# A change to a kernel

A Trainium2 kernel in raw Bass. Each change is traced through the code before it is run; then its result is given, and at the end why.

## The inputs

From the reference program:

~~~python
D_MODEL = 1024
BATCH = 1
SEQ = 256
DEPTH = 1
HEAD_DIM = 64
D_MIX = D_MODEL
GDN_HEADS = (D_MIX // 2) // HEAD_DIM
GDN_WIDTH = GDN_HEADS * HEAD_DIM
SWA_Q_HEADS = (D_MIX - GDN_WIDTH) // HEAD_DIM
SWA_KV_HEADS = 2
SWA_GROUP = SWA_Q_HEADS // SWA_KV_HEADS
SWA_WIDTH = SWA_Q_HEADS * HEAD_DIM
SWA_KV_WIDTH = SWA_KV_HEADS * HEAD_DIM
WINDOW = 128
CONV_WIDTH = 4
CHUNK = 64
D_FF = ((8 * D_MODEL // 3 + 255) // 256) * 256
PROJ_WIDTH = 4 * GDN_WIDTH + 2 * GDN_HEADS + SWA_WIDTH + 2 * SWA_KV_WIDTH
EPS = 1e-6
DEPTH_2 = 2
N_MIXERS = 2
N_HEADS = 16
HEAD_DIM_2 = D_MODEL // N_HEADS
CONV_WIDTH_2 = 3
BRANCHES = ((128, 1), (512, 4), (2048, 16))
NUM_BUCKETS = 32
MAX_DISTANCE = 2048
D_FF_2 = ((8 * D_MODEL // 3 + 255) // 256) * 256
NEG_INF = -1e30
_drawn_inputs = setup_inputs
def setup_inputs(seed=0):
    out = dict(first_inputs(seed))
    for name, value in second_inputs(seed + 1).items():
        if name != "x":
            out[name + "_2"] = value
    return out
def setup_inputs(seed=0):
    import zlib
    import numpy as np
    out = dict(_drawn_inputs(seed))
    spreads = {}
    factors = {'q_norm_w': 3.393, 'k_norm_w': 3.835, 'rel_bias_2': 3.025, 'sinks': 6.881}
    for name, (base, spread) in spreads.items():
        noise = np.random.default_rng([zlib.crc32(name.encode()), seed]).standard_normal(out[name].shape)
        drawn = base * np.exp(spread * noise) if base else spread * noise
        out[name] = __import__('jax').numpy.asarray(drawn.astype(out[name].dtype))
    for name, factor in factors.items():
        out[name] = (out[name] * factor).astype(out[name].dtype)
    return out
~~~

## The kernel

This version passes the check below. Parts that the changes do not touch are left out, as marked.

~~~python
from contextlib import ExitStack
import numpy as np
import concourse.bass as bass
from concourse import mybir
F32, F32R = mybir.dt.float32, mybir.dt.float32r
ALU, ACT, AX = mybir.AluOpType, mybir.ActivationFunctionType, mybir.AxisListType
# ... lines 7 to 12 stand in the diff
JF = FF // 256
HD = 64
EPS = 1e-6
# ... lines 16 to 25 stand in the diff
FFN_BASE = [15, 64, 113]
CONV_BASE, CONV_OUT = 48, 60
QKV_BASE, ATT_OUT = 97, 109
N_WEIGHTS = 146
MOD_START = (0, 8, 16, 20, 24)
MOD_COLS = (0, 2048, 4096, 5120)
MOD_TOTAL = MOD_START[-1]
LOOP_W = 14
# ... lines 34 to 42 left out
LOADS = [(kind, n, ROW_OF[kind, GATES_LAST.get(n, n) if kind == "w" else n])
# ... lines 44 to 54 left out
    at, n = {}, 0
    for w in range(FFN_BASE[0]):
        n += 1
        at[w] = n
# ... lines 59 to 78 left out
    at = {w: w % 3 for w in range(FFN_BASE[0])}
# ... lines 80 to 87 left out
SLOT = slots()
# ... lines 89 to 93 left out
    out, at = {}, 0
# ... lines 95 to 98 left out
C_AT, N_CONST = columns(CONSTS)
# ... lines 100 to 107 left out
class Semaphores:
    def __init__(self, new):
# ... lines 110 to 112 left out
        self.rows_summed = new("rows_summed")
# ... lines 114 to 118 left out
        self.consts_loaded = new("consts_loaded")
# ... lines 120 to 125 left out
        self.pool_zeroed = new("pool_zeroed")
# ... lines 127 to 130 left out
        self.dve_step = new("dve_step")
# ... lines 132 to 181 left out
        self.big_read_dve = new("big_read_dve")
        self.big_read_act = new("big_read_act")
        self.d_shifted = new("d_shifted")
# ... lines 185 to 191 stand in the diff
        self.p_ready = new("p_ready")
# ... lines 193 to 198 stand in the diff
        self.s_ready = new("s_ready")
        self.s_copied = new("s_copied")
# ... lines 201 to 218 left out
        self.scores_biased = new("scores_biased")
        self.negmax_ready = new("negmax_ready")
        self.exp_ready = new("exp_ready")
# ... lines 222 to 226 left out
        self.pv_lo = new("pv_lo")
# ... lines 228 to 231 left out
        self.cu_ready = new("cu_ready")
# ... lines 233 to 240 left out
def build(nc, stream, x_in, consts_in, vectors_in, gab_in, t5_onehot, t5_log, rel_bias, out):
    t5_scratch = nc.dram_tensor("t5_scratch", (16, 384), F32, kind="Internal")
    with ExitStack() as ctx:
# ... lines 244 to 246 left out
        def sb(name, shape, dt=F32, stack=ctx):
            return stack.enter_context(nc.sbuf_tensor(name, shape, dt))
# ... lines 249 to 271 left out
        soft = sb("soft", [P, 6, 8])
# ... lines 273 to 275 left out
        h_hi, h_lo = normed(0)
# ... lines 277 to 282 left out
        ident, tri, future, headsel, ones = (const(n) for n in ("ident", "tri", "future", "headsel", "ones"))
        level_mask = [consts[:, C_AT["levels"][0] + P * i:C_AT["levels"][0] + P * (i + 1)] for i in range(NEXP + 1)]
        with ExitStack() as one:
            def p1(name, shape, dt=F32):
                return sb(name, shape, dt, one)
            kqb = p1("keys_queries", [P, 12, T])
# ... lines 289 to 292 left out
            AT, X, qkT, XT = (p1(n, [P, 4, 4 * P]) for n in ("AT", "X_inv", "qkT", "XT"))
            inv_b = p1("inv_b", [P, 4 * 4 * P])
            inv_p = p1("inv_p", [P, 4 * 4 * P])
            qs = p1("qs", [P, 4, T])
# ... lines 297 to 302 stand in the diff
            gt = p1("gate_tmp", [P, 8, TT * 8])
            beta, g, Gs, coefk, coefq = (p1(n, [P, TT * 8]) for n in ("beta", "g", "Gs", "coefk", "coefq"))
            kds = p1("kds", [P, 2, 8])
            hs = p1("head_stat", [P, 3, TT * 16])
# ... lines 307 to 310 left out
        sc1 = nt[:, 0:6, :].rearrange("p a b -> p (a b)").rearrange("p (h c) -> p h c", h=4)
        eg = pT1[:, :, :].rearrange("p a b -> p (a b)")[:, 0:512].rearrange("p (a b) -> p a b", a=4)
        flat = lambda b: b.rearrange("p a b -> p (a b)")
# ... lines 314 to 323 left out
        vT = inv_p[:, 0:1024].rearrange("p (a b) -> p a b", a=4)
        pad = inv_p[:, 1024:1024 + 2 * 259].rearrange("p (a b) -> p a b", a=2)
        cacc = XT[:, 0, :]
        u0, vn, r1 = inv_b[:, 0:512], inv_b[:, 512:1024], inv_b[:, 1024:1536]
# ... lines 328 to 335 stand in the diff
        w_hi2 = sb("w_hi2", [P, 2, BLOCK], F32R)
        w_lo2 = sb("w_lo2", [P, 2, BLOCK], F32R)
# ... lines 338 to 342 left out
        cu = sb("cu_pad", [P, 2, T + 2])
# ... lines 344 to 352 left out
        A = [acc[:, 512 * i:512 * (i + 1)] for i in range(4)]
        B = [ctx.enter_context(nc.psum_tensor(f"bank{i}", [P, 512], F32)) for i in range(4, 8)]
        STAT = B[2]
        mod_bank = [STAT, B[3], B[2], B[3]]
        conv_banks = [[b[:, :] for b in B[0:3]], A[0:3]]
        Bs = [b[:, :] for b in B]
# ... lines 359 to 369 stand in the diff
        def pair_of(tiles, w):
            pair = tiles[SLOT[w] // 3][:, 0:2, :].rearrange("p two c -> p (two c)")
            return pair.rearrange("p (k two c) -> p k two c", k=KD, two=2)
# ... lines 373 to 390 left out
        block = ctx.enter_context(nc.Block())
        @block.sync
        def _(sp):
            def load(i):
                if i >= RING:
                    kind, n, _ = LOADS[i - RING]
# ... lines 397 to 426 left out
        @block.gpsimd
        def _(pool):
# ... lines 429 to 434 stand in the diff
            pool.wait_ge(s.masks_loaded, 16)
            pool.wait_ge(s.head_rms, 1)
            for gi in range(4):
                rk = hs[:, 2, 16 * (gi // 2):16 * (gi // 2) + 8].rearrange("p (i two) -> p i two", two=2)[:, :, gi % 2]
# ... lines 439 to 441 left out
            pool.wait_ge(s.t5_stored, 16)
            for gi in range(4):
# ... lines 444 to 459 stand in the diff
            pool.memset(cu[:, :, 0:2], 0.0).then_inc(s.pool_zeroed, 1)
            pool.wait_ge(s.tables_loaded, 32)
        @block.scalar
        def _(act):
            steps = [0]
            def link(ins):
                steps[0] += 1
                ins.then_inc(s.act_step, 1)
                act.wait_ge(s.act_step, steps[0])
            act.dma_start(vec[:, :], vectors_in).then_inc(s.vectors_loaded, 16)
            act.dma_start(consts[:, 0:N_FIRST], consts_in[:, 0:N_FIRST]).then_inc(s.consts_loaded, 16)
# ... lines 471 to 474 left out
            def hi(w):
# ... lines 476 to 479 left out
                act.activation(high_of(w), raw_of(r), ACT.Copy).then_inc(s.hi_ready, 1)
# ... lines 481 to 488 left out
            def root(n):
                act.wait_ge(s.inv_ready, n + 1)
                act.activation(rms[:, :], inv[:, :], ACT.Sqrt).then_inc(s.rms_ready, 1)
                if n in (2, 4):
                    act.wait_ge(s.rstd_ready, ROWED.index(n) + 1)
                    act.activation(rrow[:, :], B[3][:, 256:512], ACT.Copy).then_inc(s.row_copied, 1)
# ... lines 495 to 533 left out
            for w in range(6):
# ... lines 535 to 546 left out
                if w == 2:
                    act.wait_ge(s.gate_dve, 1)
                    act.activation(gt[:, 1, :], gt[:, 0, :], ACT.Exp).then_inc(s.gate_exp, 1)
                    act.activation(gt[:, 3, :], gt[:, 2, :], ACT.Exp).then_inc(s.gate_exp, 1)
                    act.activation(gt[:, 4, 0:8], vecs("a_log"), ACT.Exp).then_inc(s.gate_exp, 1)
                    act.wait_ge(s.gate_dve, 2)
                    act.activation(gt[:, 5, :], gt[:, 7, :], ACT.Ln).then_inc(s.gate_exp, 1)
            two = lambda b: b.rearrange("p (a b) -> p a b", a=2)
            def window_queries(w):
                act.wait_ge(s.block_used, w + 1)
                act.activation(qs[:, 2 * (w - 6):2 * (w - 6) + 2, :], two(A[w % 4]), ACT.Copy).then_inc(s.proj_evac, 1)
                act.activation(head_sq[w - 2], A[w % 4], ACT.Square).then_inc(s.head_squared, 1)
            def gates(w):
                act.wait_ge(s.block_used, w + 1)
                act.activation(zT[:, 2 * (w - 9):2 * (w - 9) + 2, :], two(A[w % 4]), ACT.Copy).then_inc(s.proj_evac, 1)
# ... lines 562 to 569 left out
            act.activation(kds[:, 1, :], kds[:, 0, :], ACT.Exp).then_inc(s.decay_act, 1)
            hi(10)
            act.wait_ge(s.block_used, 9)
            act.activation(ks[:, :], A[0][:, 0:256], ACT.Copy).then_inc(s.proj_evac, 1)
            act.activation(swa_vT, A[0][:, 256:512], ACT.Copy).then_inc(s.proj_evac, 1)
            act.activation(head_sq[6][:, 0:256], A[0][:, 0:256], ACT.Square).then_inc(s.head_squared, 1)
            act.wait_ge(s.big_ready, BIG_INDEX["eg"] + 1)
            act.activation(eg.rearrange("p a b -> p (a b)"), big("eg")[:, :], ACT.Exp).then_inc(s.big_read_act, 1)
            hi(11)
            for gi in range(4):
                act.wait_ge(s.d_shifted, gi + 1)
                act.activation(DT[:, gi, :], DT[:, gi, :], ACT.Exp).then_inc(s.d_ready, 1)
# ... lines 582 to 585 left out
            act.wait_ge(s.v_transposed, 1)
            act.activation(vs[:, :, :].rearrange("p t c -> p (t c)"), A[3][:, 0:T], ACT.Copy).then_inc(s.v_ready, 1)
# ... lines 588 to 601 stand in the diff
                for hh in range(4):
                    act.wait_ge(s.ptrans_ready, 4 * a + hh + 1)
                    act.activation(pT[:, hh, :], bank[hh][:, 0:384], ACT.Copy).then_inc(s.ptrans_copied, 1)
# ... lines 605 to 635 stand in the diff
            act.activation(zT[:, :, :], zT[:, :, :], ACT.Silu).then_inc(s.gates_ready, 1)
            act.wait_ge(s.o0_ready, 1)
            for par in range(2):
                rows = slice(64 * par, 64 * par + 64)
                act.activation(oT[rows, :, 0:P], B[2 + par][rows, :].rearrange("p (a b) -> p a b", a=4), ACT.Copy).then_inc(s.o_copied, 1)
            act.wait_ge(s.vn_ready, 1)
            act.activation(vn, B[0][:, :], ACT.Copy).then_inc(s.vn_copied, 1)
            act.wait_ge(s.o1_ready, 1)
            for par in range(2):
                rows = slice(64 * par, 64 * par + 64)
                act.activation(oT[rows, :, P:T], B[par][rows, :].rearrange("p (a b) -> p a b", a=4), ACT.Copy).then_inc(s.o_copied, 1)
# ... lines 647 to 650 left out
            for i in range(2):
                act.wait_ge(s.o_gated, i + 1)
                act.activation(h_hi[:, 2 * i:2 * i + 2, :], oT[:, 2 * i:2 * i + 2, :], ACT.Copy).then_inc(s.o_hi_done, 1)
# ... lines 654 to 662 left out
            def hid_high(f, j):
                act.wait_ge(s.ht_ready, JF * f + j + 1)
                act.activation(hid_parts(j)[0].rearrange("p a b -> p (a b)"), B[2][:, :], ACT.Copy).then_inc(s.hid_hi_ready, 1)
            def spread(f, half):
                act.wait_ge(s.bc_ready, f + half + 1)
                act.activation(along[:, 512 * half:512 * half + 512], B[3][:, :], ACT.Copy).then_inc(s.bc_copied, 1)
            def square_piece(n, i, c, t):
# ... lines 670 to 672 left out
                act.activation(sg, xt[:, t, 512 * c:512 * c + 512], ACT.Square,
                               accum_out=piece_sums[:, t, c:c + 1]).then_inc(s.piece_squared, 1)
# ... lines 675 to 764 left out
        def _(dve):
            steps = [0]
            def link(ins):
                steps[0] += 1
                ins.then_inc(s.dve_step, 1)
                dve.wait_ge(s.dve_step, steps[0])
            def lo(w):
                dve.wait_ge(s.hi_ready, w)
                dve.tensor_tensor(low_of(w), raw_of(weight_load(w)), high_of(w), ALU.subtract).then_inc(s.lo_ready, 1)
            def accumulate(m):
                r = mod_load(m)
                part = max(i for i in range(4) if MOD_START[i] <= m)
                k = m - MOD_START[part]
                mod_acc = mod_accs[part]
                dve.wait_ge(raw_landed[r % RING], 16 * (r // RING + 1))
                if k:
                    dve.wait_ge(s.mod_accumulated, m - MOD_START[1])
                if part < 2:
                    if k == 0:
                        dve.tensor_scalar(mod_acc, raw[:, r % RING, :], c_act[:, 0:1], None, ALU.mult).then_inc(s.mod_accumulated, 1)
                    else:
                        dve.scalar_tensor_tensor(out=mod_acc, in0=raw[:, r % RING, :], scalar=c_act[:, k:k + 1],
                                                 in1=mod_acc, op0=ALU.mult, op1=ALU.add).then_inc(s.mod_accumulated, 1)
                    return
                lower, upper = raw[:, r % RING, 0:BLOCK // 2], raw[:, r % RING, BLOCK // 2:]
                if k == 0:
                    link(dve.tensor_scalar(mod_acc, lower, c_act[:, 0:1], None, ALU.mult))
                else:
                    link(dve.scalar_tensor_tensor(out=mod_acc, in0=lower, scalar=c_act[:, 2 * k:2 * k + 1],
                                                  in1=mod_acc, op0=ALU.mult, op1=ALU.add))
                dve.scalar_tensor_tensor(out=mod_acc, in0=upper, scalar=c_act[:, 2 * k + 1:2 * k + 2],
                                         in1=mod_acc, op0=ALU.mult, op1=ALU.add).then_inc(s.mod_accumulated, 1)
# ... lines 797 to 860 left out
            def first_lows(quarters):
                r = weight_load(0)
                for q in quarters:
                    part = slice(2 * q, 2 * q + 2)
# ... lines 865 to 946 left out
            two = lambda b: b[:, :].rearrange("p (a b) -> p a b", a=2)
            four = lambda b: b.rearrange("p (i c) -> p i c", i=4)
# ... lines 949 to 979 left out
            def decay(gi):
                t, par = gi // 2, gi % 2
# ... lines 982 to 986 left out
                dve.tensor_tensor(four(DT[:, gi, :]), four(DT[:, gi, :]), future.unsqueeze(1).broadcast_to([P, 4, P]),
                                  ALU.add).then_inc(s.d_shifted, 1)
# ... lines 989 to 997 left out
            dve.reciprocal(ss[:, 1, :], ss[:, 0, :]).then_inc(s.head_inv, 1)
# ... lines 999 to 1001 left out
            wait_big("sk")
            dve.wait_ge(s.proj_evac, 3)
            big_read("sk", dve.scalar_tensor_tensor(out=ks[:, :], in0=ks[:, :], scalar=vecs("kn_w"), in1=big("sk")[:, 0:256],
                                                    op0=ALU.mult, op1=ALU.mult))
            for i, name in enumerate(("sq01", "sq23")):
                wait_big(name)
                big_read(name, dve.scalar_tensor_tensor(out=qs[:, 2 * i:2 * i + 2, :], in0=qs[:, 2 * i:2 * i + 2, :],
                                                        scalar=qk_w[:, :], in1=two(big(name)), op0=ALU.mult, op1=ALU.mult))
            for gi in range(4):
                dve.wait_ge(s.x_masked, gi + 1)
# ... lines 1012 to 1017 stand in the diff
                        head = 2 * a + hh // 2 + 4 * (hh % 2)
                        ins = dve.scalar_tensor_tensor(out=sc[:, hh, :], in0=const("alibi"), scalar=2.0 ** -(head + 1),
                                                       in1=bank[hh][:, 0:384], op0=ALU.mult, op1=ALU.add)
                    else:
                        ins = dve.tensor_tensor(sc[:, hh, :], t5[:, 4 * (a - 2) + hh, :], bank[hh][:, 0:384], ALU.add)
# ... lines 1023 to 1077 stand in the diff
                        next_w += 1
# ... lines 1079 to 1084 stand in the diff
            v4 = lambda ap, par: ap.rearrange("p (i two e) -> p i two e", two=2, e=HD)[:, :, par, :]
            for par in range(2):
                dve.tensor_tensor(v4(r1, par), v4(vb[:, 1, :], par), B[par][:, 0:256].rearrange("p (i e) -> p i e", e=HD),
                                  ALU.subtract).then_inc(s.r_done, 1)
# ... lines 1089 to 1093 left out
            dve.reciprocal(os_[:, 1, :], os_[:, 0, :]).then_inc(s.o_inv, 1)
# ... lines 1095 to 1101 left out
            for i in range(2):
                dve.wait_ge(s.o_hi_done, i + 1)
                dve.tensor_tensor(h_lo[:, 2 * i:2 * i + 2, :], oT[:, 2 * i:2 * i + 2, :], h_hi[:, 2 * i:2 * i + 2, :],
                                  ALU.subtract).then_inc(s.o_lo_done, 1)
# ... lines 1106 to 1114 left out
            def add_piece(r, i, c, t, last):
# ... lines 1116 to 1120 left out
                bank = acc_of[r][2 * c + t]
# ... lines 1122 to 1129 left out
            def turn(n, last):
                def low(k):
                    dve.wait_ge(s.h_hi_ready, 8 * n + 2 * (k // 2) + 2)
                    high, low = normed(n)
# ... lines 1134 to 1156 left out
            def hid_low(f, j):
                high, low = hid_parts(j)
                dve.wait_ge(s.hid_hi_ready, JF * f + j + 1)
                dve.tensor_tensor(low.rearrange("p a b -> p (a b)"), B[2][:, :], high.rearrange("p a b -> p (a b)"),
                                  ALU.subtract).then_inc(s.hid_lo_ready, 1)
            def ffn(f, following):
# ... lines 1163 to 1183 left out
                    if j:
                        hid_low(f, j)
                if following:
# ... lines 1187 to 1193 stand in the diff
                    lo(w + 2)
                    lo(w + 3)
                    dve.wait_ge(s.row_copied, 1)
# ... lines 1197 to 1203 left out
                dve.tensor_tensor(cu_in, two(c_sb), two(conv_banks[i % 2][2]), ALU.mult).then_inc(s.cu_ready, 1)
# ... lines 1205 to 1219 left out
                dve.tensor_tensor(o_lo[:, 2 * i:2 * i + 2, :], yb, o_hi[:, 2 * i:2 * i + 2, :], ALU.subtract).then_inc(s.by_lo, 1)
# ... lines 1221 to 1277 left out
        def _(pe):
            def mm(o, l, r, start, stop):
                return pe.matmul(o, l, r, start=start, stop=stop, skip_group_check=True)
# ... lines 1281 to 1335 left out
            def token_rows(w, oh_, ol_, k0, banks, order=BY_FEATURES, first=False, r=None, halfway=None, before_last=None):
                pe.wait_ge(s.lo_ready, w + 1)
                for i, (c, t) in enumerate(order):
# ... lines 1339 to 1343 left out
                    bank = banks[2 * c + t] if SLOT[w] == 2 else banks[2 * c + t].rearrange("p (a b) -> p a b", a=2)
# ... lines 1345 to 1374 left out
            two = lambda b: b[:, :].rearrange("p (a b) -> p a b", a=2)
# ... lines 1376 to 1538 left out
            rows("sk", sat, (4,))
            rows("sq01", sat, (0, 1))
            rows("sq23", sat, (2, 3))
# ... lines 1542 to 1556 stand in the diff
            def values(a, bank, pT, v, out=None):
                out = bank[0] if out is None else out
                if a > 2:
                    pe.wait_ge(s.pv_lo, a)
                elif a == 2:
                    pe.wait_ge(s.v_scaled, TT)
                for hh in range(4):
                    pe.wait_ge(s.ptrans_copied, 4 * a + hh + 1)
                    o = out[64 * (hh % 2):64 * (hh % 2) + 64, 256 * (hh // 2):256 * (hh // 2) + 256]
                    mm(o[:, 0:P], v(0, hh), pT[:, hh, 256:384], True, True)
                    mm(o[:, P:T], v(0, hh), pT[:, hh, 0:P], True, False)
                    ins = mm(o[:, P:T], v(1, hh), pT[:, hh, P:2 * P], False, True)
                ins.then_inc(s.pv_ready, 1)
            swa_q = lambda a: (lambda i: qs[:, 2 * a + i, :])
            swa_k = lambda i: ks[:, :]
            swa_v = lambda t, hh: vs[:, t, 64 * (hh % 2):64 * (hh % 2) + 64]
# ... lines 1573 to 1576 left out
            for gi in range(4):
                if gi < 3:
                    before(f"tr{gi}")
                else:
                    pe.wait_ge(s.x_copied, 1)
                pe.wait_ge(s.xt_ready, gi + 1)
# ... lines 1583 to 1625 stand in the diff
                ins = mm(B[0][:, e], inv_of(h, 0), vb[:, 0, e], True, True)
            ins.then_inc(s.u_ready, 1)
            pe.wait_ge(s.pv_lo, 2)
            row_block(W_OUT, h_hi, h_lo, 4, first=True, tiles=range(0, 3))
            pe.wait_ge(s.u_copied, 1)
            for h in range(8):
                r = slice(64 * (h % 2), 64 * (h % 2) + 64)
# ... lines 1633 to 1639 stand in the diff
            ins.then_inc(s.o0_ready, 1)
            pe.wait_ge(s.s_copied, 1)
            for par in range(2):
# ... lines 1643 to 1686 left out
            def gate_up(f, j, t, after_two=None):
                w, n = gate_block(f, j), 2 * f + 1
                wh, wl = pair_of((w_hi, w_hi2), w), pair_of((w_lo, w_lo2), w)
                high, low = normed(n)
# ... lines 1691 to 1694 left out
                tok, bank = slice(P * t, P * t + P), two(B[t])
# ... lines 1696 to 1835 left out
def lay_out(v):
# ... lines 1837 to 1867 left out
    for _, kind, n in STREAM_ORDER:
# ... lines 1869 to 1871 left out
        part = max(i for i in range(4) if MOD_START[i] <= n)
        k, at = n - MOD_START[part], MOD_COLS[part]
# ... lines 1874 to 1914 left out
~~~

## The check

Each version is built for the chip and then run in the instruction-level simulator with its race detector on. The run must end, and the outputs must be finite and agree with the reference within bounds. A version can fail by a data race, a semaphore race, a deadlock, NaN or inf, wrong values, a read of memory that it has not written, or a refusal by the build. The simulator fills memory that was never written with NaN and refuses most reads of bytes that still belong to an earlier tile.

## Change 1, to the kernel above

~~~diff
--- before.py
+++ after.py
@@ -7,6 +7,7 @@
 P = 128
 T = 256
 TT = T // P
+HALF = P // 2
 D = 1024
 KD = D // P
 FF = 2816
@@ -16,10 +17,9 @@
 BIG = 1e30
 BLOCK = 2048
 RING = 3
-PER_LEVEL = (1, 1, 2, 1, 2, 1)
-OUTPUT_BLOCKS = 6
+PER_LEVEL = (0, 1, 0, 1, 1, 1)
+OUTPUT_BLOCKS = 10
 WARM_NORM1 = 6
-EXPS_FIRST = 3
 H_SHIFT, H_ROOM = (32, 0, 32, 0, 32, 0), 96
 NEXP = 6
 W_IN, W_OUT = 0, 11
@@ -185,7 +185,6 @@
         self.d_ready = new("d_ready")
         self.d_normed = new("d_normed")
         self.x_masked = new("x_masked")
-        self.b_ready = new("b_ready")
         self.xt_ready = new("xt_ready")
         self.x_copied = new("x_copied")
         self.x_updated = new("x_updated")
@@ -193,6 +192,12 @@
         self.p_copied = new("p_copied")
         self.qt_ready = new("qt_ready")
         self.xtr_ready = new("xtr_ready")
+        self.xc_ready = new("xc_ready")
+        self.below_ready = new("below_ready")
+        self.xc_copied = new("xc_copied")
+        self.xf_ready = new("xf_ready")
+        self.xf_copied = new("xf_copied")
+        self.corner_copied = new("corner_copied")
         self.row_scaled = new("row_scaled")
         self.u_ready = new("u_ready")
         self.u_copied = new("u_copied")
@@ -297,6 +302,7 @@
             ks = p1("ks", [P, T])
             vs = p1("vs", [P, TT, P])
             pT1 = p1("probsT1", [P, 4, 384])
+            second_ident = p1("second_ident", [P, HALF])
             gab_w = p1("gab_w", [P, KD * 16])
             gab_wh = p1("gab_wh", [P, KD * 16], F32R)
             gab_wl = p1("gab_wl", [P, KD * 16], F32R)
@@ -328,8 +334,13 @@
         S1 = inv_b[:, 1536:1792]
         oT = inv_p[:, 0:1024].rearrange("p (a b) -> p a b", a=4)
         osq = inv_p[:, 1024:2048].rearrange("p (a b) -> p a b", a=4)
-        Bm = inv_b[:, :].rearrange("p (g c) -> p g c", g=4)
-        Pm = inv_p[:, :].rearrange("p (g c) -> p g c", g=4)
+        below_cols = flat(kqb[:, 8:12, :]).rearrange("p (g c) -> p g c", g=2)
+        sc_other = inv_b[:, 320:1856].rearrange("p (h c) -> p h c", h=4)
+        soft_other = inv_b[:, 1856:1904].rearrange("p (a b) -> p a b", a=6)
+        Pm = inv_p[:, 0:512].rearrange("p (g c) -> p g c", g=2)
+        XC = inv_p[:, 512:1536].rearrange("p (g c) -> p g c", g=2)
+        X_of = {1: X, 2: X, 3: XT, 4: XT, 5: X, 6: XT}
+        Pm6 = [inv_p[HALF:P, 1536:2048], inv_p[HALF:P, 512:1024]]
         t5 = sb("t5_tables", [P, 16, 384])
         o_hi = sb("o_hi", [P, KD, T], F32R)
         o_lo = sb("o_lo", [P, KD, T], F32R)
@@ -359,11 +370,27 @@
         acc_of = [None, A, Bs, A, A, A]
         turn_banks = {2: Bs[2:4] + A[0:2], 3: A, 4: Bs[2:4] + Bs[0:2], 5: Bs[2:4] + A[0:2]}
         BIGB = [B[0], B[1], B[3]]
-        HALF = P // 2
-        def first_halves(ap, l):
-            return ap.rearrange("p (n two c) -> p n two c", two=2, c=1 << l)[:, :, 0, :]
+        def halves(block, l):
+            if l % 2:
+                return block[:, 0:HALF], block[:, HALF:P]
+            v = block.rearrange("p (c two) -> p c two", two=2)
+            return v[:, :, 0], v[:, :, 1]
+        def second_by_offset(ap, l):
+            return ap.rearrange("p q (n two o) -> p q o n two", two=2, o=1 << l)[:, :, :, :, 1]
+        def turned_to_next(blocks):
+            return blocks.rearrange("p q (high two e) -> p q e high two", high=2, two=2)
+        def turned_from(blocks, l):
+            if l % 2:
+                return blocks.rearrange("p q (two e high) -> p q e high two", two=2, high=2)
+            return blocks.rearrange("p q (e high two) -> p q e high two", two=2, high=2)
+        def blocks_of(buf, p):
+            return buf[:, 2 * p:2 * p + 2, :].rearrange("p g (i c) -> p (g i) c", c=P)
+        def blocks_of_parity(buf, p, par):
+            return buf[:, 2 * p:2 * p + 2, :].rearrange("p g (i two c) -> p (g i) two c", two=2, c=P)[:, :, par, :]
         def big(name):
             return BIGB[BIG_INDEX[name] % 3]
+        def soft_of(a):
+            return soft_other if a == 1 else soft
         norm_scale = [a1[:, :], a2[:, :], vecs("mix0"), vecs("ffn0"), vecs("mix1"), vecs("ffn1"), vecs("final")]
         shift2 = mods[:, 24:32]
         gate1, gate2 = mods[:, 16:24], mods[:, 40:48]
@@ -429,6 +456,9 @@
             pool.memset(c_columns[:, :, :], 0.0).then_inc(s.pool_zeroed, 1)
             pool.memset(zero_r[:, :].bitcast(F32), 0.0).then_inc(s.pool_zeroed, 1)
             pool.memset(pad[:, :, 0:3], 0.0).then_inc(s.pool_zeroed, 1)
+            pool.wait_ge(s.consts_loaded, 16)
+            pool.tensor_copy(second_ident[:, :].rearrange("p (o n) -> p o n", o=2),
+                             second_by_offset(ident.unsqueeze(1), 1)[:, 0]).then_inc(s.pool_zeroed, 1)
             pool.wait_ge(s.t5_row, 1)
             pool.dma_start(t5_scratch.ap(), t5r[:, :]).then_inc(s.t5_stored, 16)
             four = lambda b: b.rearrange("p (i c) -> p i c", i=4)
@@ -444,16 +474,15 @@
                 pool.wait_ge(s.big_read_dve, big_reads(BIG_INDEX[f"kk{gi}"], "dve"))
                 pool.tensor_tensor(four(XT[:, gi, :]), four(AT[:, gi, :]), level_mask[0].unsqueeze(1).broadcast_to([P, 4, P]),
                                    ALU.mult).then_inc(s.x_masked, 1)
-            for l in range(1, NEXP + 1):
-                for gi in range(4):
-                    if l == 1:
-                        pool.wait_ge(s.rows_summed, 4)
-                    else:
-                        pool.wait_ge(s.p_ready, 4 * (l - 2) + gi + 1)
-                    pool.tensor_tensor(
-                        Bm[:, gi, :].rearrange("p (i c) -> p i c", i=4),
-                        AT[:, gi, :].rearrange("p (i c) -> p i c", i=4),
-                        level_mask[l].unsqueeze(1).broadcast_to([P, 4, P]), ALU.mult).then_inc(s.b_ready, 1)
+            pool.wait_ge(s.row_scaled, 1)
+            for l in range(1, NEXP):
+                for p in range(2):
+                    if l > 1:
+                        pool.wait_ge(s.p_ready, 2 * (l - 2) + p + 1)
+                    below = second_by_offset(blocks_of(AT, p), l)
+                    mask = second_by_offset(level_mask[l].unsqueeze(1), l).broadcast_to([P, 8, 1 << l, HALF >> l])
+                    pool.tensor_tensor(below_cols[:, p, :].rearrange("p (q o n) -> p q o n", q=8, o=1 << l),
+                                       below, mask, ALU.mult).then_inc(s.below_ready, 1)
             pool.wait_ge(s.x_ready, 8)
             pool.dma_start(t5[:, :, 0:256], bass.AP(t5_scratch, 0, [[1, P], [384, 16], [1, 256]])).then_inc(s.tables_loaded, 16)
             pool.dma_start(t5[:, :, 256:384], bass.AP(t5_scratch, 128, [[1, P], [384, 16], [1, 128]])).then_inc(s.tables_loaded, 16)
@@ -588,14 +617,15 @@
             gates(10)
             hi(13)
             def exps(a, sc, hhs=range(4)):
+                st = soft_of(a)
                 act.wait_ge(s.negmax_ready, a + 1)
                 for hh in hhs:
                     for part, (c0, c1) in enumerate(((0, 256), (256, 384))):
                         act.activation(sc[:, hh, c0:c1], sc[:, hh, c0:c1], ACT.Exp,
-                                       bias=soft[:, 1, 2 * hh + part:2 * hh + part + 1],
-                                       accum_out=soft[:, 2, 2 * hh + part:2 * hh + part + 1]).then_inc(s.exp_ready, 1)
+                                       bias=st[:, 1, 2 * hh + part:2 * hh + part + 1],
+                                       accum_out=st[:, 2, 2 * hh + part:2 * hh + part + 1]).then_inc(s.exp_ready, 1)
                 if a < 2 and hhs[-1] == 3:
-                    act.activation(soft[:, 3, :], soft[:, 3, :], ACT.Exp).then_inc(s.exp_ready, 1)
+                    act.activation(st[:, 3, :], st[:, 3, :], ACT.Exp).then_inc(s.exp_ready, 1)
             def probs_copy(a, bank, pT):
                 if a == 0:
                     act.wait_ge(s.row_scaled, 2)
@@ -605,31 +635,44 @@
             def pv_high(a, bank, dst):
                 act.wait_ge(s.pv_ready, a + 1)
                 act.activation(dst, bank.rearrange("p (a b) -> p a b", a=2), ACT.Copy).then_inc(s.pv_hi, 1)
-            def x_copy(l, gi, bank):
-                act.wait_ge(s.xtr_ready, 4 * l + gi + 1)
-                return act.activation((XT if l else X)[:, gi, :], bank[:, :], ACT.Copy)
+            def compact_copy(l, p):
+                act.wait_ge(s.xc_ready, 2 * (l - 1) + p + 1)
+                act.activation(XC[:, p, :], B[2 + p][:, :], ACT.Copy).then_inc(s.xc_copied, 1)
+            def below_copy(l, p):
+                act.wait_ge(s.p_ready, 2 * (l - 1) + p + 1)
+                act.activation(Pm[:, p, :], B[p][:, 0:256], ACT.Copy).then_inc(s.p_copied, 1)
+            def corner_copy(p):
+                act.wait_ge(s.p_ready, 2 * (NEXP - 1) + p + 1)
+                act.activation(Pm6[p], B[p][HALF:P, :], ACT.Copy).then_inc(s.corner_copied, 1)
+            def full_copy(n, gi, bank):
+                act.wait_ge(s.xf_ready, n)
+                act.activation(X[:, gi, :], bank[:, :], ACT.Copy).then_inc(s.xf_copied, 1)
             for gi in range(4):
-                x_copy(0, gi, big(f"tr{gi}")).then_inc(s.x_copied, 1)
-            for l in range(1, NEXP + 1):
-                for gi in range(4):
-                    act.wait_ge(s.p_ready, 4 * (l - 1) + gi + 1)
-                    act.activation(Pm[:, gi, 0:T], B[gi][:, 0:T], ACT.Copy).then_inc(s.p_copied, 1)
-                if l == 1:
-                    exps(0, sc1, range(EXPS_FIRST))
+                act.wait_ge(s.xtr_ready, gi + 1)
+                act.activation(X[:, gi, :].rearrange("p (i lo hi) -> p i hi lo", lo=4, hi=32),
+                               big(f"tr{gi}")[:, :].rearrange("p (i hi lo) -> p i hi lo", lo=4, hi=32), ACT.Copy).then_inc(s.x_copied, 1)
+            for l in range(1, NEXP):
+                for p in range(2):
+                    compact_copy(l, p)
+                    below_copy(l, p)
                 if l == 2:
-                    exps(0, sc1, range(EXPS_FIRST, 4))
+                    exps(0, sc1, range(2))
                 if l == 3:
+                    exps(0, sc1, range(2, 4))
+                if l == 4:
                     probs_copy(0, A, pT1)
+                    exps(1, sc_other, range(2))
                 if l == 5:
-                    exps(1, sc1)
-                if l == NEXP:
-                    probs_copy(1, A, pT1)
-                    pv_high(1, A[0], h_hi[:, 6:8, :])
-                if l < NEXP:
-                    for gi in range(4):
-                        x_copy(l, gi, B[gi]).then_inc(s.x_copied, 1)
-                if l == 3:
                     pv_high(0, A[0], h_hi[:, 4:6, :])
+                    exps(1, sc_other, range(2, 4))
+            corner_copy(0)
+            full_copy(1, 0, B[2])
+            corner_copy(1)
+            full_copy(2, 2, B[3])
+            full_copy(3, 1, B[0])
+            full_copy(4, 3, B[1])
+            probs_copy(1, A, pT1)
+            pv_high(1, A[0], h_hi[:, 6:8, :])
             act.wait_ge(s.u_ready, 1)
             act.activation(u0, B[0][:, :], ACT.Copy).then_inc(s.u_copied, 1)
             act.wait_ge(s.proj_evac, 6)
@@ -1012,6 +1055,7 @@
                 dve.tensor_tensor(four(XT[:, gi, :]), ident.unsqueeze(1).broadcast_to([P, 4, P]), four(XT[:, gi, :]),
                                   ALU.subtract).then_inc(s.xt_ready, 1)
             def softmax_max(a, bank, sc, hhs=range(4)):
+                st = soft_of(a)
                 for hh in hhs:
                     dve.wait_ge(s.scores_ready, 4 * a + hh + 1)
                     if a < 2:
@@ -1023,55 +1067,58 @@
                     ins.then_inc(s.scores_biased, 1)
                     dve.wait_ge(s.scores_biased, 4 * a + hh + 1)
                     for part, (c0, c1) in enumerate(((0, 256), (256, 384))):
-                        link(dve.tensor_reduce(soft[:, 0, 2 * hh + part:2 * hh + part + 1], sc[:, hh, c0:c1], AX.X, ALU.max))
+                        link(dve.tensor_reduce(st[:, 0, 2 * hh + part:2 * hh + part + 1], sc[:, hh, c0:c1], AX.X, ALU.max))
                 if hhs[-1] < 3:
                     return
                 if a < 2:
                     sk = sink2[:, 4 * a:4 * a + 4, :].rearrange("p h t -> p (h t)")
-                    link(dve.tensor_tensor(soft[:, 0, :], soft[:, 0, :], sk, ALU.max))
-                    link(dve.tensor_tensor(soft[:, 3, :], sk, soft[:, 0, :], ALU.subtract))
-                dve.tensor_scalar(soft[:, 1, :], soft[:, 0, :], -1.0, None, ALU.mult).then_inc(s.negmax_ready, 1)
+                    link(dve.tensor_tensor(st[:, 0, :], st[:, 0, :], sk, ALU.max))
+                    link(dve.tensor_tensor(st[:, 3, :], sk, st[:, 0, :], ALU.subtract))
+                dve.tensor_scalar(st[:, 1, :], st[:, 0, :], -1.0, None, ALU.mult).then_inc(s.negmax_ready, 1)
             def softmax_div(a, sc):
+                st = soft_of(a)
                 dve.wait_ge(s.exp_ready, 8 * (a + 1) + min(a + 1, 2))
                 if a < 2:
-                    link(dve.tensor_tensor(soft[:, 4, :], soft[:, 2, :], soft[:, 3, :], ALU.add))
-                    link(dve.reciprocal(soft[:, 5, :], soft[:, 4, :]))
+                    link(dve.tensor_tensor(st[:, 4, :], st[:, 2, :], st[:, 3, :], ALU.add))
+                    link(dve.reciprocal(st[:, 5, :], st[:, 4, :]))
                 else:
-                    link(dve.reciprocal(soft[:, 5, :], soft[:, 2, :]))
+                    link(dve.reciprocal(st[:, 5, :], st[:, 2, :]))
                 for hh in range(4):
                     for part, (c0, c1) in enumerate(((0, 256), (256, 384))):
-                        dve.tensor_scalar(sc[:, hh, c0:c1], sc[:, hh, c0:c1], soft[:, 5, 2 * hh + part:2 * hh + part + 1],
+                        dve.tensor_scalar(sc[:, hh, c0:c1], sc[:, hh, c0:c1], st[:, 5, 2 * hh + part:2 * hh + part + 1],
                                           None, ALU.mult).then_inc(s.probs_ready, 1)
             def pv_low(a, bank, dst, high):
                 dve.wait_ge(s.pv_hi, a + 1)
                 dve.tensor_tensor(dst, bank.rearrange("p (a b) -> p a b", a=2), high, ALU.subtract).then_inc(s.pv_lo, 1)
-            softmax_max(0, A, sc1)
             at = MOD_START[1]
             next_w = W_OUT
-            for l in range(1, NEXP + 1):
-                if l == 4:
-                    softmax_max(1, A, sc1, range(2))
-                for gi in range(4):
-                    dve.wait_ge(s.qt_ready, 4 * (l - 1) + gi + 1)
-                    if l < NEXP:
-                        if l > 1:
-                            dve.wait_ge(s.x_updated, 4 * (l - 2) + gi + 1)
-                        firsts = first_halves(X[:, gi, :], l)
-                        dve.tensor_tensor(firsts, firsts, B[gi][:, 0:T].rearrange("p (n c) -> p n c", c=1 << l),
-                                          ALU.subtract).then_inc(s.x_updated, 1)
-                    else:
-                        corner = four(XT[0:HALF, gi, :])[:, :, HALF:P]
-                        dve.tensor_tensor(corner, corner, four(B[gi][0:HALF, 0:T]), ALU.subtract).then_inc(s.xt_ready, 1)
+            softmax_max(0, A, sc1, range(2))
+            for l in range(1, NEXP):
+                now, then = X_of[l], X_of[l + 1]
+                for p in range(2):
+                    if now is not then:
+                        dve.wait_ge(s.x_updated, 4 * (l - 2) + 2 * p + 2)
+                        dve.tensor_copy(turned_to_next(blocks_of(then, p))[:, :, :, :, 1], turned_from(blocks_of(now, p), l)[:, :, :, :, 1])
+                for p in range(2):
+                    dve.wait_ge(s.qt_ready, 2 * (l - 1) + p + 1)
+                    for par, q in enumerate((B[p][:, 256:512], B[2 + p][:, 0:256])):
+                        old, new = blocks_of_parity(now, p, par), blocks_of_parity(then, p, par)
+                        if now is then:
+                            dve.tensor_tensor(new[:, :, 0:HALF], old[:, :, 0:HALF], q.rearrange("p (q c) -> p q c", q=4),
+                                              ALU.subtract).then_inc(s.x_updated, 1)
+                        else:
+                            dve.tensor_tensor(turned_to_next(new)[:, :, :, :, 0], turned_from(old, l)[:, :, :, :, 0],
+                                              q.rearrange("p (q e high) -> p q e high", q=4, high=2), ALU.subtract).then_inc(s.x_updated, 1)
+                if l == 1:
+                    softmax_max(0, A, sc1, range(2, 4))
                 if l == 2:
+                    softmax_max(1, A, sc_other, range(2))
+                if l == 3:
+                    softmax_max(1, A, sc_other, range(2, 4))
                     softmax_div(0, sc1)
-                if l == 3:
+                if l == 5:
                     pv_low(0, A[0], h_lo[:, 4:6, :], h_hi[:, 4:6, :])
-                if l == 4:
-                    softmax_max(1, A, sc1, range(2, 4))
-                if l == 5:
-                    softmax_div(1, sc1)
-                if l == NEXP:
-                    pv_low(1, A[0], h_lo[:, 6:8, :], h_hi[:, 6:8, :])
+                    softmax_div(1, sc_other)
                 for _ in range(PER_LEVEL[l - 1]):
                     if next_w < LOOP_W:
                         lo(next_w)
@@ -1079,6 +1126,19 @@
                     else:
                         accumulate(at)
                         at += 1
+            for p in range(2):
+                dve.wait_ge(s.qt_ready, 2 * (NEXP - 1) + p + 1)
+                corner = X[0:HALF, 2 * p:2 * p + 2, :].rearrange("p g (i c) -> p (g i) c", c=P)[:, :, HALF:P]
+                dve.tensor_tensor(corner, corner, B[2 + p][0:HALF, :].rearrange("p (q c) -> p q c", c=HALF),
+                                  ALU.subtract).then_inc(s.xt_ready, 1)
+            pv_low(1, A[0], h_lo[:, 6:8, :], h_hi[:, 6:8, :])
+            for _ in range(PER_LEVEL[NEXP - 1]):
+                if next_w < LOOP_W:
+                    lo(next_w)
+                    next_w += 1
+                else:
+                    accumulate(at)
+                    at += 1
             dve.wait_ge(s.s_ready, 1)
             dve.tensor_copy(S1, B[1][:, 0:256]).then_inc(s.s_copied, 1)
             dve.wait_ge(s.r_ready, 1)
@@ -1187,7 +1247,7 @@
                     lo(following + 1)
             ffn(0, CONV_BASE)
             turn(2, CONV_BASE - 1)
-            dve.wait_ge(s.pool_zeroed, 4)
+            dve.wait_ge(s.pool_zeroed, 5)
             for i in range(4):
                 w = CONV_BASE + 3 * i
                 if i == 0:
@@ -1542,15 +1602,19 @@
             def scores(a, bank, q, k):
                 for hh in range(4):
                     r = slice(64 * (hh % 2), 64 * (hh % 2) + 64)
-                    if a > 0:
+                    if a == 1:
+                        pe.wait_ge(s.scores_biased, hh + 1)
+                    elif a > 0:
                         pe.wait_ge(s.ptrans_copied, 4 * a - 4 + hh + 1)
-                        if a == 1 and hh == 0:
-                            pe.wait_ge(s.pv_lo, a)
                     mm(bank[hh][:, 0:256], q(hh // 2)[r, P:T], k(hh // 2)[r, 0:T], True, True)
                     mm(bank[hh][:, 256:384], q(hh // 2)[r, 0:P], k(hh // 2)[r, 0:P], True, True).then_inc(s.scores_ready, 1)
             def transposes(a, bank, sc, perm):
                 for hh in range(4):
                     pe.wait_ge(s.probs_ready, 8 * a + 2 * hh + 2)
+                    if a == 0:
+                        pe.wait_ge(s.scores_biased, 4 + hh + 1)
+                    elif a == 1 and hh == 0:
+                        pe.wait_ge(s.pv_lo, 1)
                     for i in range(3):
                         ins = pe.transpose(bank[hh][:, P * i:P * i + P], sc[:, hh, P * i:P * i + P], perm)
                     ins.then_inc(s.ptrans_ready, 1)
@@ -1583,43 +1647,90 @@
                 for i in range(4):
                     ins = pe.transpose(big(f"tr{gi}")[:, P * i:P * i + P], XT[:, gi, P * i:P * i + P], ident)
                 ins.then_inc(s.xtr_ready, 1)
-            for l in range(1, NEXP + 1):
-                for gi in range(4):
-                    pe.wait_ge(s.b_ready, 4 * (l - 1) + gi + 1)
-                    pe.wait_ge(s.x_copied, 4 if l == 1 else 4 * (l - 1) + gi + 1)
-                    for i in range(4):
-                        c, o = slice(P * i, P * i + P), B[gi][:, HALF * i:HALF * i + HALF]
-                        ins = mm(o.rearrange("p (n c) -> p n c", c=1 << l), Bm[:, gi, c], first_halves(X[:, gi, c], l), True, True)
-                    ins.then_inc(s.p_ready, 1)
-                if l == 3:
+            def chosen_rows(p):
+                for par in range(2):
+                    src = XT[:, 2 * p:2 * p + 2, :].rearrange("p g (i two c) -> p (g i) two c", two=2, c=P)[:, :, par, :]
+                    ins = mm(B[2 + p][HALF * par:HALF * par + HALF, :].rearrange("p (q c) -> p q c", c=P),
+                             second_ident[:, :], src, True, True)
+                ins.then_inc(s.xc_ready, 1)
+            def compact(l, p):
+                pe.wait_ge(s.x_updated, 4 * (l - 2) + 2 * p + 2)
+                for q in range(4):
+                    for par in range(2):
+                        i = 2 * (q % 2) + par
+                        ins = mm(B[2 + p][HALF * par:HALF * par + HALF, P * q:P * q + P],
+                                 halves(X_of[l][:, 2 * p + q // 2, P * i:P * i + P], l)[1], ident, True, True)
+                ins.then_inc(s.xc_ready, 1)
+            def below(l, p):
+                pe.wait_ge(s.below_ready, 2 * (l - 1) + p + 1)
+                for q in range(4):
+                    for par in range(2):
+                        gi, i = 2 * p + q // 2, 2 * (q % 2) + par
+                        at = HALF * (4 * (q // 2) + i)
+                        ins = mm(B[p][HALF * par:HALF * par + HALF, HALF * q:HALF * q + HALF],
+                                 below_cols[:, p, at:at + HALF], halves(X_of[l][:, gi, P * i:P * i + P], l)[0], True, True)
+                ins.then_inc(s.p_ready, 1)
+            def change(l, p):
+                pe.wait_ge(s.xc_copied, 2 * (l - 1) + p + 1)
+                pe.wait_ge(s.p_copied, 2 * (l - 1) + p + 1)
+                for q in range(4):
+                    for par in range(2):
+                        r = slice(HALF * par, HALF * par + HALF)
+                        o = B[2 + p][:, HALF * q:HALF * q + HALF] if par else B[p][:, 256 + HALF * q:256 + HALF * q + HALF]
+                        ins = mm(o, XC[r, p, P * q:P * q + P], Pm[r, p, HALF * q:HALF * q + HALF], True, True)
+                ins.then_inc(s.qt_ready, 1)
+            def last_below(p):
+                pe.wait_ge(s.x_updated, 4 * (NEXP - 2) + 2 * p + 2)
+                for q in range(8):
+                    gi, i = 2 * p + q // 4, q % 4
+                    ins = mm(B[p][HALF:P, HALF * q:HALF * q + HALF], AT[0:HALF, gi, P * i + HALF:P * i + P],
+                             X_of[NEXP][0:HALF, gi, P * i:P * i + HALF], True, True)
+                ins.then_inc(s.p_ready, 1)
+            def turn_full(gi, bank):
+                for i in range(4):
+                    ins = pe.transpose(bank[:, P * i:P * i + P], X_of[NEXP][:, gi, P * i:P * i + P], ident)
+                ins.then_inc(s.xf_ready, 1)
+            def last_change(p):
+                pe.wait_ge(s.xf_copied, 3 + p)
+                for q in range(8):
+                    gi, i = 2 * p + q // 4, q % 4
+                    ins = mm(B[2 + p][0:HALF, HALF * q:HALF * q + HALF], Pm6[p][:, HALF * q:HALF * q + HALF],
+                             X[HALF:P, gi, P * i + HALF:P * i + P], True, True)
+                ins.then_inc(s.qt_ready, 1)
+            pe.wait_ge(s.pool_zeroed, 4)
+            chosen_rows(0)
+            for l in range(1, NEXP):
+                for p in range(2):
+                    if l > 1:
+                        compact(l, p)
+                    elif p:
+                        pe.wait_ge(s.x_copied, 4)
+                        chosen_rows(1)
+                    else:
+                        pe.wait_ge(s.x_copied, 2)
+                    below(l, p)
+                if l == 2:
+                    scores(1, A, swa_q(1), swa_k)
+                if l == 4:
                     transposes(0, A, sc1, ident)
+                for p in range(2):
+                    change(l, p)
                 if l == 4:
-                    scores(1, A, swa_q(1), swa_k)
-                if l == NEXP:
-                    transposes(1, A, sc1, ident)
-                for gi in range(4):
-                    pe.wait_ge(s.p_copied, 4 * (l - 1) + gi + 1)
-                    for i in range(4):
-                        c = slice(P * i, P * i + P)
-                        half = slice(HALF * i, HALF * i + HALF)
-                        if l < NEXP:
-                            ins = mm(B[gi][:, half], XT[:, gi, c], Pm[:, gi, half], True, True)
-                        else:
-                            ins = mm(B[gi][0:HALF, half], Pm[:, gi, half], XT[:, gi, P * i + HALF:P * i + P], True, True)
-                    ins.then_inc(s.qt_ready, 1)
-                if l < NEXP:
-                    for gi in range(4):
-                        pe.wait_ge(s.x_updated, 4 * (l - 1) + gi + 1)
-                        for i in range(4):
-                            c = slice(P * i, P * i + P)
-                            ins = pe.transpose(B[gi][:, c], X[:, gi, c], ident)
-                        ins.then_inc(s.xtr_ready, 1)
-                if l == 3:
                     values(0, A, pT1, swa_v)
-                if l == NEXP:
-                    values(1, A, pT1, swa_v)
-            pe.wait_ge(s.xt_ready, 4 + 2)
-            inv_of = lambda h, t: XT[:, 2 * t + h % 2, P * (h // 2):P * (h // 2) + P]
+            last_below(0)
+            turn_full(0, B[2])
+            last_below(1)
+            turn_full(2, B[3])
+            pe.wait_ge(s.corner_copied, 1)
+            turn_full(1, B[0])
+            pe.wait_ge(s.corner_copied, 2)
+            turn_full(3, B[1])
+            transposes(1, A, sc_other, ident)
+            for p in range(2):
+                last_change(p)
+            values(1, A, pT1, swa_v)
+            pe.wait_ge(s.xt_ready, 4 + 1)
+            inv_of = lambda h, t: X[:, 2 * t + h % 2, P * (h // 2):P * (h // 2) + P]
             qk_of = lambda h, t: qkT[:, 2 * t + h % 2, P * (h // 2):P * (h // 2) + P]
             for h in range(8):
                 e = slice(HD * h, HD * h + HD)
@@ -1633,7 +1744,7 @@
                 e = slice(HD * h, HD * h + HD)
                 ins = mm(B[1][r, HD * (h // 2):HD * (h // 2) + HD], kd[:, e], u0[:, e], True, True)
             ins.then_inc(s.s_ready, 1)
-            pe.wait_ge(s.xt_ready, 4 + 4)
+            pe.wait_ge(s.xt_ready, 4 + 2)
             for h in range(8):
                 r = slice(64 * (h % 2), 64 * (h % 2) + 64)
                 ins = mm(B[2 + h % 2][r, P * (h // 2):P * (h // 2) + P], u0[:, HD * h:HD * h + HD], qk_of(h, 0), True, True)
~~~

### Trace

1. The hunks in order:
   - Constants: `HALF` goes global, `PER_LEVEL` becomes (0,1,0,1,1,1), `OUTPUT_BLOCKS` becomes 10, `EXPS_FIRST` goes.
   - Semaphores: `b_ready` goes, six are added.
   - Buffers: `second_ident` [128,64]; `below_cols` over `kqb[:, 8:12]`; `sc_other`, `soft_other` in `inv_b`; `Pm`, `XC`, `Pm6` in `inv_p`; `X_of` alternates X and XT.
   - Helpers: views for column orders.
   - Pool: builds `second_ident`, then five levels of `below_cols`.
   - ACT: permuted X copy, compact, below, corner and full copies, `exps` moved.
   - DVE: softmax moved to two score buffers, turned updates, final corner.
   - `pool_zeroed` wait goes from 4 to 5.
   - PE: new level matmuls in B[0..3], changed waits of `scores` and `transposes`, `inv_of` from X.

2. Work counts. Old `PER_LEVEL` sums to 8: `lo` 11, 12, 13 and five accumulates. The new one sums to 4: the same three `lo` and one accumulate. The later four move to `OUTPUT_BLOCKS` (5+6 = 1+10). The lines that spend `OUTPUT_BLOCKS` and build `LOADS` are left out; the total and order agree.

3. `second_ident`. Column o*32+n of `second_by_offset(ident.unsqueeze(1), 1)[:, 0]` is identity column 4n+2+o. Pool waits `consts_loaded` 16 and increments `pool_zeroed` to 4, where PE waits before `chosen_rows(0)`. Earlier Pool counts do not move, and `cu` becomes the fifth, matched by the new wait of 5. Which constants the first DMA holds is left out.

4. Are the column orders consistent? Write b6..b0 for a column's bits. The `x_copied` activation stores it at `(lo hi)`: b1 b0 b6 b5 b4 b3 b2.
   - Level 1, odd: the top bit is b1; the remaining order b0,b6..b2 is (o n), as in `below_cols` and `second_ident`.
   - Level 2, even: the last bit is b2; the rest is b1 b0 b6..b3, again (o n). The turn `(e high two)` to `(high two e)` gives b3 b2 b1 b0 b6 b5 b4.
   - Level 3 takes b3 at the top, level 4 takes b4 at the end. The turn then gives b5 b4 b3 b2 b1 b0 b6.
   - Level 5 takes b5 at the top; its odd form `(two e high)` turns into b6 b5 ... b0, natural order.
   So XT holds X in natural order when level 6 starts. Rows were never permuted, so contraction with AT is right.

5. Is the algebra kept? `below` gives the second rows of A times X's first columns. `XC` holds X's second columns transposed, so `change` gives X[:, second] times that product, which DVE subtracts from the first columns. Index check, q=3, par=1, p=1: gi=3, i=3, column offset 64*7. `blocks_of_parity` maps q to (q//2, q%2), the same block, and q's PSUM columns are 64*3. The second halves are carried over by the `tensor_copy` with index 1.

6. Last level: `last_below` forms A21·X11 at partitions 64:128. `turn_full` puts X transposed in buffer X. `last_change` forms Pm6ᵀ·X22ᵀ, the transposed corner at rows 0:64, columns 64:128. DVE subtracts there, and `inv_of` reads X, with the orientation that XT had before. ACT and DVE keep each corner on its own partitions.

7. PSUM row tiles. The Trainium skill's PSUM page says two row tiles must not write one bank together. `change` has par 0 on rows 0:64 into B[p] and par 1 on rows 64:128 into B[2+p]: different banks. `last_below` goes to B[p], `last_change` to B[2+p]. `chosen_rows`, `compact` and `below` use all rows with two column tiles. Every matmul of the inverse starts afresh, so cleared bits hurt nothing.

8. PSUM reuse. `change` waits `xc_copied` and `p_copied`, so ACT has left both banks. `compact(2,0)` waits `x_updated` 2, after both parities of p=0 are read; `compact(5,1)` waits 16, the total after level 4. `last_below(0)` waits 18, `last_below(1)` 20, of 20. `turn_full(1, B[0])` waits `corner_copied` 1, `turn_full(3, B[1])` waits 2. `last_change(0)` at `xf_copied` 3 has gi 0, 2, 1 done, which frees B[2], B[3] and B[0].

9. Does `below(1, 0)` at `x_copied` 2 overwrite a `tr` bank still being read? Three banks cycle over B0, B1, B3, and tr3 reuses tr0's bank, as `pe.wait_ge(s.x_copied, 1)` shows. If tr0 sits in B3, then tr1 is in B0, tr2 in B1 and tr3 in B3. In that case 2 frees B0, and the wait for 4 before `chosen_rows(1)` frees B3 and B1. Another placement would race. `BIG_INDEX` is left out, so this stays open; the split of 2 and 4 fits exactly that one placement.

10. SBUF hazards of X and XT. DVE's copy into XT at level 2 first waits `x_updated`, itself after `qt_ready` of level 1, hence after `chosen_rows` has read XT. Level 4's copy into X follows PE's level-2 reads. DVE's read after write is covered: level 3's subtract waits `qt_ready`, which follows `compact`'s wait on level 2's `x_updated`. The copy has no increment. The SBUF copy is followed by increments on the same queue, which the Trainium skill calls strict FIFO for VectorE, though it warns that queueing alone does not make data visible. The readers here wait on a later completion with the pipeline flush in between, so this closes with a small reserve.

11. Aliases. `corner_copy(1)` overwrites part of `XC` for p=0, last read by `change(5,0)`, before the `p_ready` 12 it waits for. `oT`, `u0` and `S1` are written after later PE increments. `sc_other` spans 320:1856 and `soft_other` 1856:1904, disjoint. Early users of `inv_b` and of `kqb[8:12]` are partly left out; for the latter Pool waits `big_read_dve` for `kk0` to `kk3` and `row_scaled` 1. Pool's level l waits `p_ready` 2(l-2)+p+1, so `below_cols` is rewritten only after use.

12. Softmax order and deadlock. DVE biases head group 0 before and after level 1; `scores(1)` in level 2 waits `scores_biased` 1 to 4. ACT runs `exps(0)` in levels 2 and 3, reaching `exp_ready` 9, which `softmax_div(0)` wants in DVE's level 3. PE's `transposes(0)` in level 4 waits `probs_ready` and `scores_biased` 8, both from level 3. `values(0)` follows `change(4)`, with ACT's `probs_copy(0)` in its level 4. `pv_high(0)` in ACT's level 5 feeds `pv_low(0)`; `exps(1)` ends at 18, the wait of `softmax_div(1)`. `transposes(1)` then needs `probs_ready` 16 and `pv_lo` 1, both before DVE's wait on `last_change`. No cycle appears.

13. Operand forms. The turned views are [128, q, 32, 2], three free dimensions, and parity stride 256 merges over g and i. Each DVE operation has at most one PSUM input. Pool touches only SBUF. SBUF grows by 256 bytes per partition.

14. Weighing. No fault follows from the printed lines. The riskiest access is `below(1, 0)` into B[0]; it is closed only if tr1 is the last `tr` in B0. The other reserves are hidden early users of aliased buffers. The forecast is that the version passes.

Verdict before the run: it passes the check (chance of passing: 77 in 100).

### Result

The version passed the check.

## Why change 1 passed

A near version failed with a data race:

~~~text
RaceCondition: Single-core race (core 0)
READ(cu_pad) without proper synchronization with prior op WRITE(cu_pad) which is Pool instruction #31, but this READ is only synchronized with Pool instructions through #28.
Prior Instruction I-447 :  PL Memset out=[dt.float32@cu_pad_set:[[516, 128], [258, 2], [1, 2]]] mode=Const constant=0  update:S[pool_zeroed]++1
[cut]
~~~

From that version to this one:

~~~diff
--- before.py
+++ after.py
@@ -1248,5 +1248,5 @@
             ffn(0, CONV_BASE)
             turn(2, CONV_BASE - 1)
-            dve.wait_ge(s.pool_zeroed, 4)
+            dve.wait_ge(s.pool_zeroed, 5)
             for i in range(4):
                 w = CONV_BASE + 3 * i
~~~

The easiest place to break was the shared count `pool_zeroed`. Before the change Pool raised it by three early memsets (`c_columns`, `zero_r`, `pad`), and the memset of `cu[:, :, 0:2]` was the fourth, so `dve.wait_ge(s.pool_zeroed, 4)` covered it. The change puts the `second_ident` copy, which also increments the count, ahead of it. The count now reaches 4 at that copy, and `cu` is fifth.

The near version kept the wait at 4. The message names the `cu_pad` memset, Pool #31, with the read ordered only through Pool #28. Likely #28 is the last `below_cols` multiply, reached through `below_ready`, since two `dma_start` lines to `t5` stand between it and the memset. The reader's line is cut from the message; it is likely in the convolution after the wait. `dve.wait_ge(s.pool_zeroed, 5)` is the only line that differs, and it restores the order.

PE's own `pe.wait_ge(s.pool_zeroed, 4)` before `chosen_rows(0)` is right at 4, since it wants the copy. The rule comes from the code: a wait on a shared counter must name at least the position of the increment it needs. The Trainium skill's architecture page ("Trainium Architecture — The Big Picture") says the engines synchronize only through semaphores. The chip was not run.

The trace in hindsight. Step 3 decided it: it saw that `cu` "becomes the fifth, matched by the new wait of 5", which is exactly the line the near version lacks. Step 14 ranked `below(1, 0)` into B[0] as the riskiest access instead, on a guess: step 9 rests on `BIG_INDEX`, whose lines are left out. The pass speaks for the placement with tr0 in B3, as the others would put tr2 or tr3 in B0 after the wait for 2. It also settles, for the simulator, the doubts left in steps 3 and 11 about the first constants DMA and the early users of the aliased buffers. Step 2's `OUTPUT_BLOCKS` spending rested on left-out lines too.

To carry over. When a change inserts an increment into a semaphore counted by position, recount every later increment and each wait on that semaphore, and check which instruction each value now stands for.
